# MoE expert loop: one gather per expert, a smaller slot-position table, and a per-bank handover of the final sums

A Trainium2 kernel in raw Bass, reviewed for correctness before it was run.

## The reference

~~~python
import jax, jax.numpy as jnp
from jax import lax
import numpy as np
D_MODEL = 1024
BATCH = 1
SEQ = 256
DEPTH = 1
D_MIX = D_MODEL
D_ATTN = D_MIX // 2
HEAD_DIM_ATTN = 64
N_HEADS_ATTN = D_ATTN // HEAD_DIM_ATTN
D_MLSTM = D_MIX - D_ATTN
HEAD_DIM_MLSTM = 128
N_HEADS_MLSTM = D_MLSTM // HEAD_DIM_MLSTM
IN_SPLITS = (D_ATTN, 2 * D_ATTN, 3 * D_ATTN, 3 * D_ATTN + D_MLSTM, 3 * D_ATTN + 2 * D_MLSTM,
             3 * D_ATTN + 3 * D_MLSTM, 3 * D_ATTN + 3 * D_MLSTM + N_HEADS_MLSTM)
D_IN = 3 * D_ATTN + 3 * D_MLSTM + 2 * N_HEADS_MLSTM
DILATED_BRANCHES = ((128, 1), (512, 4), (2048, 16))
MAX_WINDOW = 2048
Q_BLOCK = 128
CONV_K = 4
MLSTM_CHUNK = 64
N_EXPERTS = 32
TOP_K = 4
D_FF = D_MODEL
SWIGLU_LIMIT = 7.0
SWIGLU_ALPHA = 1.702
EXPERT_BLOCK = 128
EPS = 1e-6
kernel_name = 'hybrid_dilated_attn_mlstm_moe'
def rmsnorm(x, g):
    xf = x.astype(jnp.float32)
    y = xf * lax.rsqrt(jnp.mean(xf * xf, axis=-1, keepdims=True) + EPS)
    return (y * g.astype(jnp.float32)).astype(x.dtype)
def alibi_slopes(n):
    return jnp.exp2(-8.0 * jnp.arange(1, n + 1, dtype=jnp.float32) / n)
def dilated_sliding_attention(q, k, v, slopes):
    B, H, S, Dh = q.shape
    pad = ((0, 0), (0, 0), (MAX_WINDOW, 0), (0, 0))
    k_pad = jnp.pad(k, pad)
    v_pad = jnp.pad(v, pad)
    n_blocks = S // Q_BLOCK
    def query_block(blk):
        t0 = blk * Q_BLOCK
        qb = lax.dynamic_slice_in_dim(q, t0, Q_BLOCK, axis=2)
        pos = t0 + jnp.arange(Q_BLOCK)
        outs, lses = [], []
        for window, dil in DILATED_BRANCHES:
            dist = dil * jnp.arange(window // dil + 1)
            kpos = pos[:, None] - dist[None, :]
            idx = (kpos + MAX_WINDOW).reshape(-1)
            kg = jnp.take(k_pad, idx, axis=2).reshape(B, H, Q_BLOCK, -1, Dh)
            vg = jnp.take(v_pad, idx, axis=2).reshape(B, H, Q_BLOCK, -1, Dh)
            s = jnp.einsum('bhqd,bhqnd->bhqn', qb, kg).astype(jnp.float32)
            s = s - slopes[:, None, None] * dist.astype(jnp.float32)
            s = jnp.where(kpos >= 0, s, -jnp.inf)
            m = jnp.max(s, axis=-1, keepdims=True)
            p = jnp.exp(s - m)
            denom = jnp.sum(p, axis=-1)
            o = jnp.einsum('bhqn,bhqnd->bhqd', p, vg.astype(jnp.float32)) / denom[..., None]
            outs.append(o)
            lses.append(m[..., 0] + jnp.log(denom))
        w = jax.nn.softmax(jnp.stack(lses), axis=0)
        return jnp.einsum('rbhq,rbhqd->bhqd', w, jnp.stack(outs))
    o = lax.map(query_block, jnp.arange(n_blocks))
    return jnp.moveaxis(o, 0, 2).reshape(B, H, S, Dh).astype(q.dtype)
def mlstm_chunkwise(q, k, v, i_pre, f_pre):
    B, NH, S, DH = q.shape
    L = MLSTM_CHUNK
    nc = S // L
    def chunks(t):
        return jnp.moveaxis(t.astype(jnp.float32).reshape(B, NH, nc, L, *t.shape[3:]), 2, 0)
    log_f = jax.nn.log_sigmoid(f_pre.astype(jnp.float32))
    causal = jnp.tril(jnp.ones((L, L), dtype=bool))
    def step(carry, inp):
        C, n, m = carry
        qc, kc, vc, ic, lfc = inp
        b = jnp.cumsum(lfc, axis=-1)
        log_d = jnp.where(causal, b[..., :, None] - b[..., None, :] + ic[..., None, :], -jnp.inf)
        log_inter = b + m[..., None]
        m_t = jnp.maximum(log_inter, jnp.max(log_d, axis=-1))
        d = jnp.exp(log_d - m_t[..., None])
        inter = jnp.exp(log_inter - m_t)
        s = jnp.einsum('bhtd,bhsd->bhts', qc, kc) * d
        num = jnp.einsum('bhts,bhse->bhte', s, vc) + inter[..., None] * jnp.einsum('bhtd,bhde->bhte', qc, C)
        den = jnp.sum(s, axis=-1) + inter * jnp.einsum('bhtd,bhd->bht', qc, n)
        h = num / jnp.maximum(jnp.abs(den), jnp.exp(-m_t))[..., None]
        b_last = b[..., -1]
        log_w = b_last[..., None] - b + ic
        m_new = jnp.maximum(b_last + m, jnp.max(log_w, axis=-1))
        w = jnp.exp(log_w - m_new[..., None])
        decay = jnp.exp(b_last + m - m_new)
        C_new = decay[..., None, None] * C + jnp.einsum('bhs,bhsd,bhse->bhde', w, kc, vc)
        n_new = decay[..., None] * n + jnp.einsum('bhs,bhsd->bhd', w, kc)
        return (C_new, n_new, m_new), h
    init = (jnp.zeros((B, NH, DH, DH), jnp.float32), jnp.zeros((B, NH, DH), jnp.float32),
            jnp.zeros((B, NH), jnp.float32))
    _, hs = lax.scan(step, init, (chunks(q), chunks(k), chunks(v), chunks(i_pre), chunks(log_f)))
    return jnp.moveaxis(hs, 0, 2).reshape(B, NH, S, DH)
def moe_ffn(h, w_router, b_router, w_gate_up, b_gate_up, w_down, b_down):
    B, S, D = h.shape
    T = B * S
    A = T * TOP_K
    xf = h.reshape(T, D)
    logits = jnp.dot(xf, w_router).astype(jnp.float32) + b_router.astype(jnp.float32)
    top_v, top_e = lax.top_k(logits, TOP_K)
    gates = jax.nn.softmax(top_v, axis=-1)
    flat_e = top_e.reshape(A)
    order = jnp.argsort(flat_e).astype(jnp.int32)
    sizes = jnp.bincount(flat_e, length=N_EXPERTS)
    starts = jnp.cumsum(sizes) - sizes
    psizes = (sizes + EXPERT_BLOCK - 1) // EXPERT_BLOCK * EXPERT_BLOCK
    pends = jnp.cumsum(psizes)
    pstarts = pends - psizes
    e_sorted = flat_e[order]
    dest = pstarts[e_sorted] + (jnp.arange(A) - starts[e_sorted])
    n_blocks = -(-A // EXPERT_BLOCK) + N_EXPERTS
    n_slots = n_blocks * EXPERT_BLOCK
    slot_assign = jnp.full((n_slots,), A, jnp.int32).at[dest].set(order)
    slot_token = slot_assign // TOP_K
    slot_gate = jnp.concatenate([gates.reshape(A), jnp.zeros((1,), jnp.float32)])[slot_assign]
    block_expert = jnp.minimum(jnp.searchsorted(pends, jnp.arange(n_blocks) * EXPERT_BLOCK, side='right'),
                               N_EXPERTS - 1)
    x_ext = jnp.concatenate([xf, jnp.zeros((1, D), xf.dtype)], axis=0)
    def expert_block(args):
        tok, e = args
        xb = x_ext[tok]
        gu = jnp.dot(xb, w_gate_up[e]) + b_gate_up[e]
        gate = jnp.minimum(gu[:, :D_FF], SWIGLU_LIMIT)
        up = jnp.clip(gu[:, D_FF:], -SWIGLU_LIMIT, SWIGLU_LIMIT)
        act = gate * jax.nn.sigmoid(SWIGLU_ALPHA * gate) * (up + 1.0)
        return jnp.dot(act, w_down[e]) + b_down[e]
    ys = lax.map(expert_block, (slot_token.reshape(n_blocks, EXPERT_BLOCK), block_expert))
    ys = ys.reshape(n_slots, D) * slot_gate[:, None].astype(ys.dtype)
    out = jax.ops.segment_sum(ys, slot_token, num_segments=T + 1)[:T]
    return out.reshape(B, S, D)
def setup_inputs(seed: int = 0) -> dict:
    key = jax.random.key(seed)
    ks = jax.random.split(key, 20)
    def nrm(k, shape, scale):
        return scale * jax.random.normal(k, shape, jnp.float32)
    L = DEPTH
    return {
        'x': nrm(ks[0], (BATCH, SEQ, D_MODEL), 1.0),
        'norm1_g': 1.0 + nrm(ks[1], (L, D_MODEL), 0.1),
        'w_in': nrm(ks[2], (L, D_MODEL, D_IN), D_MODEL ** -0.5),
        'q_norm_g': 1.0 + nrm(ks[3], (L, HEAD_DIM_ATTN), 0.1),
        'k_norm_g': 1.0 + nrm(ks[4], (L, HEAD_DIM_ATTN), 0.1),
        'conv_w': nrm(ks[5], (L, CONV_K, D_MLSTM), CONV_K ** -0.5),
        'conv_b': nrm(ks[6], (L, D_MLSTM), 0.02),
        'w_mq': nrm(ks[7], (L, N_HEADS_MLSTM, HEAD_DIM_MLSTM, HEAD_DIM_MLSTM), HEAD_DIM_MLSTM ** -0.5),
        'w_mk': nrm(ks[8], (L, N_HEADS_MLSTM, HEAD_DIM_MLSTM, HEAD_DIM_MLSTM), HEAD_DIM_MLSTM ** -0.5),
        'b_igate': nrm(ks[9], (L, N_HEADS_MLSTM), 0.1),
        'b_fgate': jnp.linspace(3.0, 6.0, N_HEADS_MLSTM)[None, :] + nrm(ks[10], (L, N_HEADS_MLSTM), 0.1),
        'mh_norm_g': 1.0 + nrm(ks[11], (L, N_HEADS_MLSTM, HEAD_DIM_MLSTM), 0.1),
        'w_out': nrm(ks[12], (L, D_MIX, D_MODEL), D_MIX ** -0.5),
        'norm2_g': 1.0 + nrm(ks[13], (L, D_MODEL), 0.1),
        'w_router': nrm(ks[14], (L, D_MODEL, N_EXPERTS), D_MODEL ** -0.5),
        'b_router': nrm(ks[15], (L, N_EXPERTS), 0.01),
        'w_gate_up': nrm(ks[16], (L, N_EXPERTS, D_MODEL, 2 * D_FF), D_MODEL ** -0.5),
        'b_gate_up': nrm(ks[17], (L, N_EXPERTS, 2 * D_FF), 0.02),
        'w_down': nrm(ks[18], (L, N_EXPERTS, D_FF, D_MODEL), D_FF ** -0.5),
        'b_down': nrm(ks[19], (L, N_EXPERTS, D_MODEL), 0.02),
    }
def reference(x, norm1_g, w_in, q_norm_g, k_norm_g, conv_w, conv_b, w_mq, w_mk, b_igate, b_fgate,
              mh_norm_g, w_out, norm2_g, w_router, b_router, w_gate_up, b_gate_up, w_down, b_down):
    B, S, _ = x.shape
    slopes = alibi_slopes(N_HEADS_ATTN)
    def heads(t, nh, dh):
        return t.reshape(B, S, nh, dh).transpose(0, 2, 1, 3)
    for l in range(DEPTH):
        h = rmsnorm(x, norm1_g[l])
        z = jnp.einsum('bsd,de->bse', h, w_in[l])
        q_a, k_a, v_a, x_m, v_m, o_m, i_pre, f_pre = jnp.split(z, IN_SPLITS, axis=-1)
        qa = rmsnorm(heads(q_a, N_HEADS_ATTN, HEAD_DIM_ATTN), q_norm_g[l]) * (HEAD_DIM_ATTN ** -0.5)
        ka = rmsnorm(heads(k_a, N_HEADS_ATTN, HEAD_DIM_ATTN), k_norm_g[l])
        va = heads(v_a, N_HEADS_ATTN, HEAD_DIM_ATTN)
        attn = dilated_sliding_attention(qa, ka, va, slopes)
        attn = attn.transpose(0, 2, 1, 3).reshape(B, S, D_ATTN).astype(x.dtype)
        xp = jnp.pad(x_m, ((0, 0), (CONV_K - 1, 0), (0, 0)))
        xc = conv_b[l] + xp[:, 0:S, :] * conv_w[l, 0]
        for j in range(1, CONV_K):
            xc = xc + xp[:, j:j + S, :] * conv_w[l, j]
        xc = jax.nn.silu(xc).reshape(B, S, N_HEADS_MLSTM, HEAD_DIM_MLSTM)
        qm = jnp.einsum('bshd,hde->bhse', xc, w_mq[l])
        km = jnp.einsum('bshd,hde->bhse', xc, w_mk[l]) * (HEAD_DIM_MLSTM ** -0.5)
        vm = heads(v_m, N_HEADS_MLSTM, HEAD_DIM_MLSTM)
        ig = (i_pre + b_igate[l]).transpose(0, 2, 1)
        fg = (f_pre + b_fgate[l]).transpose(0, 2, 1)
        hm = mlstm_chunkwise(qm, km, vm, ig, fg)
        hm = rmsnorm(hm, mh_norm_g[l][:, None, :])
        hm = hm.transpose(0, 2, 1, 3).reshape(B, S, D_MLSTM).astype(x.dtype)
        mlstm_out = jax.nn.sigmoid(o_m) * hm
        mixed = jnp.concatenate([attn, mlstm_out], axis=-1)
        x = x + jnp.einsum('bse,ed->bsd', mixed, w_out[l])
        x = x + moe_ffn(rmsnorm(x, norm2_g[l]), w_router[l], b_router[l], w_gate_up[l], b_gate_up[l],
                        w_down[l], b_down[l])
    return x
_drawn_inputs = setup_inputs
def setup_inputs(seed=0):
    import zlib
    import numpy as np
    out = dict(_drawn_inputs(seed))
    spreads = {}
    factors = {'b_igate': 64.0, 'b_gate_up': 5.54, 'b_down': 6.461}
    for name, (base, spread) in spreads.items():
        noise = np.random.default_rng([zlib.crc32(name.encode()), seed]).standard_normal(out[name].shape)
        drawn = base * np.exp(spread * noise) if base else spread * noise
        out[name] = __import__('jax').numpy.asarray(drawn.astype(out[name].dtype))
    for name, factor in factors.items():
        out[name] = (out[name] * factor).astype(out[name].dtype)
    return out
~~~

## The kernel before

This version passed the check below.

Parts that the change does not touch are left out, as marked.

~~~python
from contextlib import ExitStack
import numpy as np
import concourse.bass as bass
from concourse import mybir
F32 = mybir.dt.float32
BF16 = mybir.dt.bfloat16
I32 = mybir.dt.int32
U32 = mybir.dt.uint32
ALU = mybir.AluOpType
ACT = mybir.ActivationFunctionType
AX = mybir.AxisListType
P = 128
SEQ = 256
D = 1024
T = SEQ // P
KD = D // P
HALF = D // 2
BANK = 512
HA, DA = 8, 64
HM, DM = 4, 128
TAPS = 4
NE, TOPK = 32, 4
FF = D
CAP = 64
LAST = 4
ACC = (2, 3, 4, 5)
TURN = (0, 1, 6, 7)
ROUNDS = SEQ // CAP
LIMIT, ALPHA = 7.0, 1.702
EPS = 1e-6
MASKED = -1e30
NOWHERE = -1000.0
SW = P + SEQ
WINS = 4
WARM = (12, 2, 3, 12, 2, 6)
# ... lines 36 to 45 left out
def layer_kernel(nc, x, norm1_g, w_in, q_norm_g, k_norm_g, conv_w, conv_b, w_mq, w_mk, b_igate, b_fgate,
                 mh_norm_g, w_out, norm2_g, w_router, b_router, w_gate_up, b_gate_up, w_down, b_down,
                 attn_bias, out):
    with ExitStack() as ctx:
        def sb(name, shape, dt=F32):
            return ctx.enter_context(nc.sbuf_tensor(name, shape, dt))
        def sem(name):
            return ctx.enter_context(nc.semaphore(name))
# ... lines 54 to 71 left out
        PADW = SEQ + TAPS - 1
# ... lines 73 to 142 left out
        top_f = sb("top_f", [P, T, TOPK])
        nv0 = sb("nv0", [P, T])
        gate4 = sb("gate4", [P, T, TOPK])
        gsum = sb("gsum", [P, T])
        eq, eqg = (mix_flat[:, i * T * TOPK * NE:(i + 1) * T * TOPK * NE].rearrange("p (t j e) -> p t j e", t=T, j=TOPK)
                   for i in range(2))
        mask = sb("mask", [P, T, NE])
        gate = sb("gate", [P, T, NE])
        gate_t = attn_tmp[0:NE, 2 * BANK:2 * BANK + SEQ]
        pos = sb("pos", [P, T, NE + 1])
        pmax = sb("pmax", [P, 1])
        pm1 = sb("pm1", [1, 1])
        flag = sb("flag", [1, 1], I32)
        pick = sb("pick", [P, T, CAP], BF16)
        pickg = attn_tmp[:, 2 * BANK + SEQ:3 * BANK].rearrange("p (t n) -> p t n", t=T)
        bank = [ctx.enter_context(nc.psum_tensor(f"bank{i}", [P, BANK], F32)) for i in range(8)]
        ld_x = [sem(f"ld_x{t}") for t in range(T)]
        ld_g1 = sem("ld_g1")
        ld_vec = sem("ld_vec")
# ... lines 162 to 173 left out
        pool_step = sem("pool_step")
        consts = sem("consts")
        dve_step = sem("dve_step")
        act_step = sem("act_step")
# ... lines 178 to 289 left out
        BLOCKS = [0, HALF, 3 * HALF, 2 * HALF, 4 * HALF, 5 * HALF]
# ... lines 291 to 295 left out
        def _(sp):
# ... lines 297 to 346 left out
            for j in range(4):
                load_d(0, j)
            def weights(base):
                def next_gu(n, e, u):
                    sp.wait_ge(brow_used, n - 1)
# ... lines 352 to 355 left out
                def next_d(n, e):
                    for j in range(4):
                        sp.wait_ge(d_used, 4 * (n - 1) + j + 1)
                        load_d(e, j)
                with sp.Fori(0, (NE - LAST) // 2 - 1) as i:
                    for u in range(2):
                        e = 2 * i + 2 + u
                        next_gu(base + e, e, u)
                        next_d(base + e - 1, e - 1)
                first = NE - LAST
                next_gu(base + first, first, 0)
                next_d(base + first - 1, first - 1)
                next_d(base + first, first)
                for e in range(first + 1, NE):
                    next_gu(base + e, e, e % 2)
                    next_d(base + e, e)
            weights(0)
            more = overflow(sp)
            with sp.If(more > 0):
                with sp.Fori(1, ROUNDS) as r:
                    base = r * NE
                    for u in range(2):
                        sp.wait_ge(brow_used, base + u - 1)
                        load_brow(u, u)
                        for k in range(KD):
                            sp.wait_ge(gu_used, KD * (base + u - 2) + k + 1)
                            load_gu(u, u, k)
                    for j in range(4):
                        sp.wait_ge(d_used, 4 * (base - 1) + j + 1)
                        load_d(0, j)
                    weights(base)
            for t in range(T):
                for c in range(2):
# ... lines 389 to 393 left out
        def _(pool):
            pool.memset(ident[:, :], 0.0).then_inc(pool_step, 1)
            pool.memset(ones[:, :], 1.0).then_inc(pool_step, 1)
            pool.iota(slot_i[:, :].rearrange("p (d n) -> p d n", d=2), pattern=[[0, 2], [1, CAP]], base=0,
                      channel_multiplier=0).then_inc(pool_step, 1)
            pool.wait_ge(pool_step, 3)
            pool.affine_select(out=ident[:, :], in_=ident[:, :], compare_op=ALU.not_equal, fill=1.0, base=0,
                               pattern=[[-1, P]], channel_multiplier=1).then_inc(consts, 1)
            pool.affine_select(out=before[:, :], in_=ones[:, :], compare_op=ALU.is_gt, fill=0.0, base=0,
                               pattern=[[1, P]], channel_multiplier=-1).then_inc(consts, 1)
            pool.tensor_copy(slot[:, :], slot_i[:, :]).then_inc(consts, 1)
            pool.memset(xm[:, :, 0:TAPS - 1], 0.0).then_inc(consts, 1)
            pool.memset(vm[:, :, :, DM:DM + 1], 1.0).then_inc(consts, 1)
            pool.memset(ones_r, 1.0).then_inc(consts, 1)
            pool.memset(pos[:, :, NE:NE + 1], NOWHERE).then_inc(consts, 1)
            pool.wait_ge(x_turned, 4)
            pool.memset(sel, 0.0).then_inc(pool_step, 1)
            pool.wait_ge(pool_step, 4)
            pool.affine_select(out=sel, in_=sel, compare_op=ALU.not_equal, fill=1.0, base=0,
                               pattern=[[-1, HM], [0, P]], channel_multiplier=1).then_inc(consts, 1)
            for h in range(HM):
                pool.wait_ge(m_exp, h + 1)
                diag = e_m[:, h, :].rearrange("p (b n) -> p b n", b=3)[:, 0:3:2, :]
                pool.affine_select(out=diag, in_=diag, compare_op=ALU.is_ge, fill=0.0, base=0,
                                   pattern=[[0, 2], [1, P]], channel_multiplier=-1).then_inc(m_sel, 1)
            for t, n in ((0, D), (1, HALF)):
                pool.wait_ge(hi_ready, t + 1)
                pool.wait_ge(h2_norm, t + 1)
                pool.tensor_tensor(hn[:, t, 0:n], hn[:, t, 0:n], parts[:, t, 0, 0:n], ALU.subtract).then_inc(rest_1, 1)
                pool.wait_ge(mid_ready, t + 1)
                pool.tensor_tensor(parts[:, t, 2, 0:n], hn[:, t, 0:n], parts[:, t, 1, 0:n], ALU.subtract).then_inc(lo_ready, 1)
        @block.scalar
        def _(act_e):
# ... lines 427 to 447 left out
                    act.activation(sq[:, t, :], bank[n][:, :], ACT.Square).then_inc(qk_sq, 1)
            for s in range(2):
                act.wait_ge(qk_ms, 2 * s + 2)
                act.activation(rsqk[:, s], ssqk[:, s], ACT.Ln, scale=1.0 / DA, bias=eps[:, 0:1]).then_inc(act_step, 1)
                act.wait_ge(act_step, 3 + s)
                act.activation(rsqk[:, s], rsqk[:, s], ACT.Exp, scale=-0.5).then_inc(qk_rs, 1)
            for i in range(2):
                act.wait_ge(z_xm, i + 1)
                if i == 0:
                    act.wait_ge(consts, 7)
                act.activation(xm[:, 2 * i:2 * i + 2, TAPS - 1:PADW], bank[6 + i][:, :].rearrange("p (h n) -> p h n", h=2),
                               ACT.Copy).then_inc(xm_read, 1)
            act.wait_ge(f_neg, 1)
            act.activation(rows_l, rows_l, ACT.Exp).then_inc(act_step, 1)
            act.wait_ge(act_step, 5)
            act.activation(rows_l, rows_l, ACT.Ln, bias=1.0).then_inc(f_log, 1)
            act.wait_ge(conv_ready, HM)
            act.activation(sig_c, conv, ACT.Sigmoid).then_inc(conv_sig, 1)
            act.preload_act_table_set("natural_log_exp_and_others")
# ... lines 467 to 485 left out
            for h in range(HA + 2):
# ... lines 487 to 494 left out
                if h in (3, 5, 7, 9):
                    mixed_a((h - 3) // 2)
                if h >= 2 and h % 2 == 0 and h <= 8:
                    n = h // 2 - 1
                    act.wait_ge(z_fill, n + 1)
# ... lines 500 to 571 left out
            act.activation(gate_t, bank[6][0:NE, 0:SEQ], ACT.Copy).then_inc(bank6_read, 1)
            def expert(n, u):
                act.wait_ge(slots_turned, n + 1)
                act.activation(s_sb[:, u, :], bank[6][:, 0:SEQ], ACT.Copy).then_inc(slots_ready, 1)
# ... lines 576 to 581 left out
                act.activation(y_sb, bank[6][:, :], ACT.Copy).then_inc(bank6_read, 1)
            with act.Fori(0, NE // 2) as i:
                for u in range(2):
                    expert(2 * i + u, u)
            more = overflow(act)
            with act.If(more > 0):
                with act.Fori(NE // 2, ROUNDS * NE // 2) as i:
                    for u in range(2):
                        expert(2 * i + u, u)
        @block.vector
        def _(dve):
            steps = [0]
            def step(ins):
                steps[0] += 1
                ins.then_inc(dve_step, 1)
# ... lines 597 to 599 left out
            for t in range(T):
                dve.wait_ge(x_rs, t + 1)
                dve.tensor_scalar(hn[:, t, :], xres[:, t, :], rs1[:, t:t + 1], None, ALU.mult).then_inc(x_norm, 1)
            dve.wait_ge(g1_turned, 1)
            dve.tensor_copy(vec[:, R_G1:R_G1 + KD], bank[0][:, 0:KD]).then_inc(g1_ready, 1)
# ... lines 605 to 612 left out
            for s in range(2):
                for t in range(T):
                    dve.wait_ge(qk_sq, 2 * s + t + 1)
                    dve.tensor_reduce(ssqk[:, s, t, :], sq[:, t, :].rearrange("p (h n) -> p h n", h=HA), AX.X,
                                      ALU.add).then_inc(qk_ms, 1)
                if s == 0:
                    continue
# ... lines 620 to 626 left out
            dve.wait_ge(z_if, T)
            dve.tensor_copy(if_c, bank[4][:, 0:T * 2 * HM].rearrange("p (t s h) -> p t s h", t=T, s=2)).then_inc(if_copied, 1)
            dve.wait_ge(vec_turned, 1)
            step(dve.tensor_copy(vec[:, KD:ROWS], bank[5][:, KD:ROWS]))
            settle()
            step(dve.tensor_scalar(qkg[:, 0:1], vec[:, R_QG:R_QG + 1], float(DA) ** -0.5, None, ALU.mult))
            dve.tensor_copy(qkg[:, 1:2], vec[:, R_KG:R_KG + 1]).then_inc(vec_ready, 1)
            dve.wait_ge(if_turned, 1)
            dve.wait_ge(ld_small, 16 * 2)
            dve.wait_ge(consts, 7)
            step(dve.tensor_scalar(rows_f, bank[4][0:HM, SEQ:2 * SEQ], bif[:, 1:2], None, ALU.add))
            step(dve.tensor_scalar(rows_i, bank[4][0:HM, 0:SEQ], bif[:, 0:1], None, ALU.add))
            settle()
            dve.scalar_tensor_tensor(out=rows_l, in0=rows_f, scalar=-1.0, in1=rows_f, op0=ALU.mult, op1=ALU.min).then_inc(f_neg, 1)
            dve.wait_ge(xm_read, 2)
            for j in range(TAPS):
                for h in range(HM):
                    tap = vec[:, R_CW + j * HM + h:R_CW + j * HM + h + 1]
                    if j == 0:
                        step(dve.tensor_scalar(conv[:, h, :], xm[:, h, 0:SEQ], tap, vec[:, R_CB + h:R_CB + h + 1],
                                               ALU.mult, ALU.add))
                    else:
                        ins = dve.scalar_tensor_tensor(out=conv[:, h, :], in0=xm[:, h, j:j + SEQ], scalar=tap,
                                                       in1=conv[:, h, :], op0=ALU.mult, op1=ALU.add)
                        if j < TAPS - 1:
                            step(ins)
                        else:
                            ins.then_inc(conv_ready, 1)
                if j < TAPS - 1:
                    settle()
            dve.wait_ge(f_log, 1)
            step(dve.scalar_tensor_tensor(out=rows_f, in0=rows_f, scalar=0.0, in1=rows_l, op0=ALU.min, op1=ALU.subtract))
            settle()
            step(dve.tensor_tensor_scan(rows_b, ones_r, rows_f, 0.0, ALU.mult, ALU.add))
            settle()
            step(dve.tensor_tensor(rows_i, rows_i, rows_b, ALU.subtract))
            settle()
            step(dve.tensor_tensor_scan(rows_a[:, :], ones_r, rows_i, 0.0, ALU.mult, ALU.max))
            settle()
            dve.scalar_tensor_tensor(out=rows_l, in0=rows_b, scalar=-1.0, in1=rows_a[:, :], op0=ALU.mult,
                                     op1=ALU.subtract).then_inc(rows_ready, 1)
            def softmax(h):
# ... lines 669 to 673 left out
                for t in range(T):
                    lo, hi = (0, P) if t == 0 else (P, SW)
                    step(dve.tensor_tensor_reduce(out=p_a[:, h % 2, lo:hi], in0=bank[4 + h % 2][:, lo:hi],
                                                  in1=bias_a[:, h, lo:hi], scale=1.0, scalar=MASKED, op0=ALU.add,
                                                  op1=ALU.max, accum_out=mx[:, h, t:t + 1]))
                settle()
                dve.tensor_scalar(nmx[:, h, :], mx[:, h, :], -1.0, None, ALU.mult).then_inc(s_max, 1)
            def normalise(h):
                dve.wait_ge(s_exp, 2 * h + 2)
                step(dve.reciprocal(rden[:, h, :], den[:, h, :]))
                settle()
                for t in range(T):
                    lo, hi = (0, P) if t == 0 else (P, SW)
                    dve.tensor_scalar(p_a[:, h % 2, lo:hi], p_a[:, h % 2, lo:hi], rden[:, h, t:t + 1], None,
                                      ALU.mult).then_inc(p_ready, 1)
            def decay(h):
                a_bc = bank[6 + h // 2][:, (h % 2) * SEQ:(h % 2 + 1) * SEQ]
                dve.tensor_scalar(e_m[:, h, 0:SEQ], a_bc, acol[:, 0, 0, h:h + 1], 0.0, ALU.subtract, ALU.max)\
                    .then_inc(m_arg1, 1)
                dve.wait_ge(m_arg1, h + 1)
                dve.tensor_scalar(e_m[:, h, SEQ:SW], a_bc[:, P:SEQ], acol[:, 0, 1, h:h + 1], 0.0,
                                  ALU.subtract, ALU.max).then_inc(m_arg, 1)
            def weighed(h):
                dve.wait_ge(m_scores, h + 1)
# ... lines 698 to 729 left out
            settle()
            step(dve.tensor_tensor(dm[:, :, :], rm[:, :, :], rm[:, :, :], ALU.mult))
            settle()
            dve.wait_ge(m_ss, T * HM)
            dve.tensor_tensor(ssm[:, :, :], ssm[:, :, :], dm[:, :, :], ALU.mult).then_inc(m_ms, 1)
            dve.wait_ge(m_rs, 1)
            step(dve.tensor_tensor(rm[:, :, :], rm[:, :, :], rsm[:, :, :], ALU.mult))
            settle()
            dve.wait_ge(om_sig, 1)
# ... lines 739 to 743 left out
            def add_x(t, c):
                dve.wait_ge(mixed, 2 * t + c + 1)
                xs = xres[:, t, c * BANK:(c + 1) * BANK]
                dve.tensor_tensor(xs, bank[ACC[2 * t + c]][:, :], xs, ALU.add).then_inc(x1_ready, 1)
            def sum_x(t):
                dve.wait_ge(x1_ss, 2 * t + 2)
                dve.tensor_tensor(ss2[:, t:t + 1], ss2h[:, t, 0:1], ss2h[:, t, 1:2], ALU.add).then_inc(ss2_sum, 1)
            def norm_x(t):
                dve.wait_ge(x1_rs, t + 1)
                dve.tensor_scalar(hn[:, t, :], xres[:, t, :], rs2[:, t:t + 1], None, ALU.mult).then_inc(h2_norm, 1)
            def turned_1(i):
                dve.wait_ge(h2_turned, 3 + i)
# ... lines 756 to 769 left out
            for t in range(T):
                dve.wait_ge(logits, t + 1)
                dve.wait_ge(x1_rs, t + 1)
                step(dve.scalar_tensor_tensor(out=lg[:, t, :], in0=bank[ACC[t]][:, 0:NE], scalar=rs2[:, t:t + 1],
                                              in1=br[:, :], op0=ALU.mult, op1=ALU.add))
                if t == 0:
                    norm_x(1)
            for t in range(T):
                dve.wait_ge(dve_step, steps[0] - 1 + t)
                dve.max(top_v[:, t, :], lg[:, t, :]).then_inc(top_max, 1)
            dve.wait_ge(top_max, 1)
            step(dve.max_index(top_i[:, 0, :], top_v[:, 0, :], lg[:, 0, :]))
            dve.wait_ge(top_max, 2)
            step(dve.max_index(top_i[:, 1, :], top_v[:, 1, :], lg[:, 1, :]))
            dve.tensor_scalar(nv0[:, :], top_v[:, :, 0], -1.0, None, ALU.mult).then_inc(top_ready, 1)
            dve.wait_ge(hi_ready, T)
            dve.wait_ge(h2_norm, T)
            dve.tensor_tensor(hn[:, 1, HALF:D], hn[:, 1, HALF:D], parts[:, 1, 0, HALF:D], ALU.subtract).then_inc(rest_half, 1)
            settle()
            step(dve.tensor_copy(top_f[:, :, :], top_i[:, :, 0:TOPK]))
            settle()
            step(dve.tensor_tensor(eq, expert_no.unsqueeze(1).unsqueeze(1).broadcast_to([P, T, TOPK, NE]),
                                   top_f[:, :, :].unsqueeze(3).broadcast_to([P, T, TOPK, NE]), ALU.is_equal))
            settle()
            dve.tensor_reduce(mask[:, :, :], eq.rearrange("p t j e -> p t e j"), AX.X, ALU.add).then_inc(mask_ready, 1)
            dve.wait_ge(top_exp, T)
            step(dve.reciprocal(gsum[:, :], gsum[:, :]))
            settle()
            step(dve.tensor_tensor(gate4[:, :, :], gate4[:, :, :], gsum[:, :].unsqueeze(2).broadcast_to([P, T, TOPK]), ALU.mult))
            settle()
            step(dve.tensor_tensor(eqg, eq, gate4[:, :, :].unsqueeze(3).broadcast_to([P, T, TOPK, NE]), ALU.mult))
            settle()
            dve.tensor_reduce(gate[:, :, :], eqg.rearrange("p t j e -> p t e j"), AX.X, ALU.add).then_inc(gates_ready, 1)
            dve.wait_ge(mid_ready, T)
            dve.wait_ge(rest_half, 1)
            dve.tensor_tensor(parts[:, 1, 2, HALF:D], hn[:, 1, HALF:D], parts[:, 1, 1, HALF:D], ALU.subtract).then_inc(lo_half, 1)
            dve.wait_ge(ranks, 1)
            dve.wait_ge(mask_ready, 1)
            step(dve.scalar_tensor_tensor(out=pos[:, :, 0:NE], in0=bank[0][:, 0:T * NE].rearrange("p (t n) -> p t n", t=T),
                                          scalar=-NOWHERE, in1=mask[:, :, :], op0=ALU.add, op1=ALU.mult))
            settle()
            step(dve.tensor_scalar(pos[:, :, 0:NE], pos[:, :, 0:NE], NOWHERE, None, ALU.add))
            settle()
            dve.tensor_reduce(pmax[:, :], pos[:, :, 0:NE], AX.XY, ALU.max).then_inc(pmax_ready, 1)
            def take(e):
                for t in range(T):
                    ins = dve.tensor_scalar(pick[:, t, :], slot[:, 0:CAP], pos[:, t, bass.ds(e, 1)], None, ALU.is_equal)
                ins.then_inc(picked, 1)
            dve.wait_ge(gates_ready, 1)
            take(0)
            dve.wait_ge(pmax_turned, 1)
            step(dve.tensor_reduce(pm1[:, :], bank[0][0:1, 0:P], AX.X, ALU.max))
            settle()
            dve.tensor_scalar(flag[:, :], pm1[:, :], float(CAP), None, ALU.is_ge).then_inc(flag_ready, 1)
            dve.engine_nop().then_inc(gu_read, 1)
            def gained():
                return dve.tensor_tensor(xe_t, bank[7][:, :].rearrange("p (k n) -> p k n", k=KD),
                                         vec[:, R_G2:R_G2 + KD].unsqueeze(2).broadcast_to([P, KD, CAP]), ALU.mult)
            def expert(e, n, g):
                dve.wait_ge(gathered, g + 1)
                take(e + 1)
                for t in range(T):
                    ins = dve.tensor_scalar(pickg[:, t, :], slot[:, :], pos[:, t, bass.ds(e, 1)],
                                            gate[:, t, bass.ds(e, 1)], ALU.is_equal, ALU.mult)
                ins.then_inc(pickg_ready, 1)
                dve.wait_ge(gu_used, KD * n + KD)
                dve.tensor_scalar(gate_c, bank[0][:, :], LIMIT, None, ALU.min).then_inc(gate_cut, 1)
                dve.tensor_scalar(up_c, bank[1][:, :], LIMIT, -LIMIT, ALU.min, ALU.max).then_inc(gu_read, 1)
                dve.wait_ge(gate_cut, n + 1)
                dve.wait_ge(gu_read, n + 2)
                dve.scalar_tensor_tensor(out=act, in0=up_c, scalar=1.0, in1=gate_c, op0=ALU.add, op1=ALU.mult).then_inc(act_half, 1)
                dve.wait_ge(act_half, n + 1)
                dve.wait_ge(sig_ready, n + 1)
                dve.tensor_tensor(act, act, sig_g, ALU.mult).then_inc(act_ready, 1)
                dve.wait_ge(gathered, g + 2)
                gained().then_inc(xe_ready, 1)
            dve.wait_ge(gathered, 1)
            gained().then_inc(xe_ready, 1)
            with dve.Fori(0, NE) as e:
                expert(e, e, e)
            more = overflow(dve)
            with dve.If(more > 0):
                with dve.Fori(1, ROUNDS) as r:
                    dve.wait_ge(pickg_ready, NE * r)
                    dve.wait_ge(picked, (NE + 1) * r)
                    dve.tensor_scalar(pos[:, :, :], pos[:, :, :], -float(CAP), None, ALU.add).then_inc(moved, 1)
                    dve.wait_ge(moved, r)
                    take(0)
                    dve.wait_ge(gathered, (NE + 1) * r + 1)
                    gained().then_inc(xe_ready, 1)
                    with dve.Fori(0, NE) as e:
                        expert(e, r * NE + e, r * (NE + 1) + e)
            for t in range(T):
                for c in range(2):
                    dve.wait_ge(acc_final, t + 1)
                    xs = xres[:, t, c * BANK:(c + 1) * BANK]
                    dve.tensor_tensor(xs, bank[ACC[2 * t + c]][:, :], xs, ALU.add).then_inc(x_final, 1)
        @block.tensor
        def _(pe):
            def keep_warm(n):
                for _ in range(n):
                    pe.matmul(bank[1][:, 0:P], ones[:, :], ident[:, :], start=True, stop=True)
            pe.wait_ge(consts, 1)
            keep_warm(WARM[0])
            for t in range(T):
# ... lines 875 to 940 left out
            def score(h):
# ... lines 942 to 946 left out
                for t in range(T):
                    lo, hi = (0, P) if t == 0 else (P, SW)
                    mm = pe.matmul(bank[4 + h % 2][:, lo:hi], qk_t[r:r + DA, 0, h // 2, t * P:(t + 1) * P],
                                   qk_t[r:r + DA, 1, h // 2, 0:(t + 1) * P], start=True, stop=True)
                mm.then_inc(scores, 1)
            def turn_p(h):
# ... lines 953 to 956 left out
            def attend(j):
# ... lines 958 to 964 left out
                for r in range(2):
                    at = (2 * j + r) * DA
                    pe.matmul(dst[r * DA:(r + 1) * DA, :], v_a[:, 0, at:at + DA], pt_a[:, r, 0:SEQ], start=True, stop=False,
                              skip_group_check=True)
                for r in range(2):
                    at = (2 * j + r) * DA
                    pe.matmul(dst[r * DA:(r + 1) * DA, P:SEQ], v_a[:, 1, at:at + DA], pt_a[:, r, SEQ:SW],
                              start=False, stop=True, skip_group_check=True).then_inc(o_ready, 1)
            def fill(i):
                b, t, q = 4 + i // 8, (i // 4) % 2, i % 4
# ... lines 975 to 984 left out
            def m_score(h):
# ... lines 986 to 989 left out
                s_b = bank[6 + h % 2]
                pe.matmul(s_b[:, 0:SEQ], km_t[:, h, 0:P], qm_t[:, h, :], start=True, stop=True)
                pe.matmul(s_b[:, SEQ:SW], km_t[:, h, P:SEQ], qm_t[:, h, P:SEQ], start=True, stop=True).then_inc(m_scores, 1)
            def m_sum(h):
                if h == 0:
# ... lines 995 to 997 left out
                g = e_m[:, h, :]
                pe.matmul(bank[h // 2][:, at:at + DM + 1], g[:, 0:P], vm[:, 0, h, :], start=True, stop=True)
                dst = bank[6 + h // 2][:, at:at + DM + 1]
                pe.matmul(dst, g[:, P:SEQ], vm[:, 0, h, :], start=True, stop=False)
                pe.matmul(dst, g[:, SEQ:SW], vm[:, 1, h, :], start=False, stop=True).then_inc(m_num, 1)
            for h in range(HA + 2):
                if h < HA:
# ... lines 1005 to 1008 left out
                        pe.wait_ge(rows_ready, 1)
                        for s, rows in ((0, rows_i), (1, rows_l)):
                            for t in range(T):
                                at = (s * T + t) * HM
                                mm = pe.transpose(bank[2][:, at:at + HM], rows[:, t * P:(t + 1) * P], ident[0:HM, 0:HM])
                        mm.then_inc(cols_turned, 1)
                        fill(0)
                    fill(2 * h + 1)
                if h == 0:
                    pe.wait_ge(consts, 8)
                    pe.wait_ge(xm_read, 2)
                    for m in range(HM):
                        mm = pe.matmul(bank[6 + m // 2][:, (m % 2) * SEQ:(m % 2 + 1) * SEQ], sel[:, m, :], rows_a[:, :],
                                       start=True, stop=True)
                    mm.then_inc(a_spread, 1)
                if h in (3, 4):
                    if h == 3:
                        pe.wait_ge(ld_wm, 32)
                        pe.wait_ge(xc_ready, 1)
# ... lines 1028 to 1030 left out
                    for m in range(HM):
                        mm = pe.matmul(bank[6 + m // 2][:, (m % 2) * SEQ:(m % 2 + 1) * SEQ], (wmq, wmk)[h - 3][:, m, :],
                                       xc[:, m, :], start=True, stop=True)
                        if m % 2:
                            mm.then_inc(qkm, 1)
                if h == 5:
                    m_score(0)
                    m_score(1)
                if h >= 3 and h % 2:
                    attend((h - 3) // 2)
                if 1 <= h <= HA:
# ... lines 1042 to 1091 left out
            pe.wait_ge(mask_ready, 1)
            pe.matmul(bank[0][:, 0:NE], before[:, :], mask[:, 0, :], start=True, stop=True)
            pe.matmul(bank[0][:, NE:2 * NE], ones[:, :], mask[:, 0, :], start=True, stop=False)
            pe.matmul(bank[0][:, NE:2 * NE], before[:, :], mask[:, 1, :], start=False, stop=True).then_inc(ranks, 1)
            keep_warm(WARM[4])
            pe.wait_ge(gates_ready, 1)
            for t in range(T):
                mm = pe.transpose(bank[6][0:NE, t * P:(t + 1) * P], gate[:, t, :], ident[:, :])
            mm.then_inc(gate_turned, 1)
            pe.wait_ge(pmax_ready, 1)
            pe.transpose(bank[0][0:1, 0:P], pmax[:, :], ident[:, :]).then_inc(pmax_turned, 1)
            def gather(g):
                pe.wait_ge(picked, g + 1)
                for k in range(KD):
                    for t in range(T):
                        for i in range(3):
                            mm = pe.matmul(bank[7][:, k * CAP:(k + 1) * CAP], parts[:, t, i, k * P:(k + 1) * P], pick[:, t, :],
                                           start=(t + i == 0), stop=(t == T - 1 and i == 2))
                mm.then_inc(gathered, 1)
            keep_warm(WARM[5])
            pe.wait_ge(lo_ready, 2)
            pe.wait_ge(lo_half, 1)
            gather(0)
            def start_sum(t):
                if t == 0:
# ... lines 1117 to 1119 left out
                    pe.wait_ge(top_max, T)
                for c in range(2):
                    mm = pe.matmul(bank[ACC[2 * t + c]][:, :], gate_t[:, t * P:(t + 1) * P], bdn[:, c * BANK:(c + 1) * BANK],
                                   start=True, stop=False, skip_group_check=True)
                if t == T - 1:
                    mm.then_inc(y_spread, 1)
            def spread(n, u, t, done=None):
                pe.wait_ge(bank6_read, n + 2)
                for c in range(2):
                    mm = pe.matmul(bank[ACC[2 * t + c]][:, :], s_sb[c * CAP:(c + 1) * CAP, u, t * P:(t + 1) * P],
                                   y_sb[c * CAP:(c + 1) * CAP, :], start=False, stop=False, skip_group_check=True)
                if done:
                    mm.then_inc(done, 1)
                elif t == T - 1:
                    mm.then_inc(y_spread, 1)
            def expert(n, g, u, times, meanwhile=None):
                pe.wait_ge(gu_read, n + 1)
                pe.wait_ge(ld_brow[u], 16 * times + 16)
                for i in range(4):
                    h, c = i // 2, i % 2
                    mm = pe.matmul(bank[h][c * CAP:(c + 1) * CAP, :], ones[32 * i:32 * i + 1, 0:CAP],
                                   brow[32 * i:32 * i + 1, u, :], start=True, stop=False, skip_group_check=True)
                mm.then_inc(brow_used, 1)
                pe.wait_ge(xe_ready, g + 1)
                for k in range(KD):
                    pe.wait_ge(ld_gu[u * KD + k], 16 * times + 16)
                    for h in range(2):
                        for c in range(2):
                            at = h * FF + c * BANK
                            mm = pe.matmul(bank[h][c * CAP:(c + 1) * CAP, :], xe_t[:, k, :], gu[:, u, k, at:at + BANK],
                                           start=False, stop=(k == KD - 1), skip_group_check=True)
                    mm.then_inc(gu_used, 1)
                pe.wait_ge(pickg_ready, n + 1)
                pe.wait_ge(bank6_read, n + 1)
                for t in range(T):
                    mm = pe.transpose(bank[6][:, t * P:(t + 1) * P], pickg[:, t, :], ident[:, :])
                mm.then_inc(slots_turned, 1)
                gather(g + 1)
                if meanwhile:
                    meanwhile(0)
                else:
                    spread(n - 1, 1 - u, 0)
                pe.wait_ge(act_ready, n + 1)
                pe.wait_ge(slots_ready, n + 1)
                for k in range(4):
                    mm = pe.transpose(bank[6][:, k * P:(k + 1) * P], act[:, k * P:(k + 1) * P], ident[:, :])
                mm.then_inc(act_turned, 1)
                if meanwhile:
                    meanwhile(1)
                else:
                    spread(n - 1, 1 - u, 1)
                pe.wait_ge(act_t_ready, n + 1)
                for k in range(KD):
                    if k % 2 == 0:
                        pe.wait_ge(ld_d[k // 2], 16 * n + 16)
                    at = (k % 4) * P + (k // 4) * CAP
                    for c in range(2):
                        mm = pe.matmul(bank[6][c * CAP:(c + 1) * CAP, :], act_t[:, at:at + CAP], dn[:, k, c * BANK:(c + 1) * BANK],
                                       start=(k == 0), stop=(k == KD - 1), skip_group_check=True)
                    if k % 2:
                        mm.then_inc(d_used, 1)
            def experts(r, meanwhile=None):
                n, g, times = r * NE, r * (NE + 1), r * (NE // 2)
                expert(n, g, 0, times, meanwhile)
                with pe.Fori(0, NE // 2 - 1) as i:
                    expert(n + 2 * i + 1, g + 2 * i + 1, 1, times + i)
                    expert(n + 2 * i + 2, g + 2 * i + 2, 0, times + i + 1)
                expert(n + NE - 1, g + NE - 1, 1, times + NE // 2 - 1)
            experts(0, start_sum)
            more = overflow(pe)
            with pe.If(more > 0):
                with pe.Fori(1, ROUNDS) as r:
                    gather(r * (NE + 1))
                    experts(r)
                pe.wait_ge(bank6_read, ROUNDS * NE + 1)
            for t in range(T):
                spread(NE - 1, 1, t, acc_final)
_INS = ['x', 'norm1_g', 'w_in', 'q_norm_g', 'k_norm_g', 'conv_w', 'conv_b', 'w_mq', 'w_mk', 'b_igate', 'b_fgate',
        'mh_norm_g', 'w_out', 'norm2_g', 'w_router', 'b_router', 'w_gate_up', 'b_gate_up', 'w_down', 'b_down']
def kernel(**inputs):
    import concourse.bacc as _bacc
    from concourse.bass_utils import run_bass_kernel_spmd as _run
    nc = _bacc.Bacc("TRN2", target_bir_lowering=False, num_devices=1, dynamic_dma_scratch_size=1024)
    arrays, args = {}, []
    given = [(name, np.ascontiguousarray(inputs[name])) for name in _INS] + [("attn_bias", attention_bias())]
    for name, a in given:
        arrays[f"in_{name}"] = a
        args.append(nc.dram_tensor(f"in_{name}", a.shape, mybir.dt.from_np(a.dtype), kind="ExternalInput").ap())
    args.append(nc.dram_tensor("out", (1, SEQ, D), F32, kind="ExternalOutput").ap())
# ... lines 1209 to 1212 left out
~~~

## The change

Each round of 32 experts used to gather 33 times. The 33rd gather served a dummy expert whose column in `pos` was preset to `NOWHERE`. The change peels off the last expert of a round so that it neither picks nor gathers ahead, drops the dummy column with its Pool memset, and lets one index `n` count experts and gathers alike. The closing accumulation also signals after each PSUM bank, so the residual add of one bank can start while the next bank is still being finished.

~~~diff
--- before.py
+++ after.py
@@ -148,9 +148,9 @@
                    for i in range(2))
         mask = sb("mask", [P, T, NE])
         gate = sb("gate", [P, T, NE])
         gate_t = attn_tmp[0:NE, 2 * BANK:2 * BANK + SEQ]
-        pos = sb("pos", [P, T, NE + 1])
+        pos = sb("pos", [P, T, NE])
         pmax = sb("pmax", [P, 1])
         pm1 = sb("pm1", [1, 1])
         flag = sb("flag", [1, 1], I32)
         pick = sb("pick", [P, T, CAP], BF16)
@@ -404,9 +404,8 @@
             pool.tensor_copy(slot[:, :], slot_i[:, :]).then_inc(consts, 1)
             pool.memset(xm[:, :, 0:TAPS - 1], 0.0).then_inc(consts, 1)
             pool.memset(vm[:, :, :, DM:DM + 1], 1.0).then_inc(consts, 1)
             pool.memset(ones_r, 1.0).then_inc(consts, 1)
-            pool.memset(pos[:, :, NE:NE + 1], NOWHERE).then_inc(consts, 1)
             pool.wait_ge(x_turned, 4)
             pool.memset(sel, 0.0).then_inc(pool_step, 1)
             pool.wait_ge(pool_step, 4)
             pool.affine_select(out=sel, in_=sel, compare_op=ALU.not_equal, fill=1.0, base=0,
@@ -453,9 +452,9 @@
                 act.activation(rsqk[:, s], rsqk[:, s], ACT.Exp, scale=-0.5).then_inc(qk_rs, 1)
             for i in range(2):
                 act.wait_ge(z_xm, i + 1)
                 if i == 0:
-                    act.wait_ge(consts, 7)
+                    act.wait_ge(consts, 6)
                 act.activation(xm[:, 2 * i:2 * i + 2, TAPS - 1:PADW], bank[6 + i][:, :].rearrange("p (h n) -> p h n", h=2),
                                ACT.Copy).then_inc(xm_read, 1)
             act.wait_ge(f_neg, 1)
             act.activation(rows_l, rows_l, ACT.Exp).then_inc(act_step, 1)
@@ -632,9 +631,9 @@
             step(dve.tensor_scalar(qkg[:, 0:1], vec[:, R_QG:R_QG + 1], float(DA) ** -0.5, None, ALU.mult))
             dve.tensor_copy(qkg[:, 1:2], vec[:, R_KG:R_KG + 1]).then_inc(vec_ready, 1)
             dve.wait_ge(if_turned, 1)
             dve.wait_ge(ld_small, 16 * 2)
-            dve.wait_ge(consts, 7)
+            dve.wait_ge(consts, 6)
             step(dve.tensor_scalar(rows_f, bank[4][0:HM, SEQ:2 * SEQ], bif[:, 1:2], None, ALU.add))
             step(dve.tensor_scalar(rows_i, bank[4][0:HM, 0:SEQ], bif[:, 0:1], None, ALU.add))
             settle()
             dve.scalar_tensor_tensor(out=rows_l, in0=rows_f, scalar=-1.0, in1=rows_f, op0=ALU.mult, op1=ALU.min).then_inc(f_neg, 1)
@@ -804,14 +803,14 @@
             dve.wait_ge(rest_half, 1)
             dve.tensor_tensor(parts[:, 1, 2, HALF:D], hn[:, 1, HALF:D], parts[:, 1, 1, HALF:D], ALU.subtract).then_inc(lo_half, 1)
             dve.wait_ge(ranks, 1)
             dve.wait_ge(mask_ready, 1)
-            step(dve.scalar_tensor_tensor(out=pos[:, :, 0:NE], in0=bank[0][:, 0:T * NE].rearrange("p (t n) -> p t n", t=T),
+            step(dve.scalar_tensor_tensor(out=pos[:, :, :], in0=bank[0][:, 0:T * NE].rearrange("p (t n) -> p t n", t=T),
                                           scalar=-NOWHERE, in1=mask[:, :, :], op0=ALU.add, op1=ALU.mult))
             settle()
-            step(dve.tensor_scalar(pos[:, :, 0:NE], pos[:, :, 0:NE], NOWHERE, None, ALU.add))
-            settle()
-            dve.tensor_reduce(pmax[:, :], pos[:, :, 0:NE], AX.XY, ALU.max).then_inc(pmax_ready, 1)
+            step(dve.tensor_scalar(pos[:, :, :], pos[:, :, :], NOWHERE, None, ALU.add))
+            settle()
+            dve.tensor_reduce(pmax[:, :], pos[:, :, :], AX.XY, ALU.max).then_inc(pmax_ready, 1)
             def take(e):
                 for t in range(T):
                     ins = dve.tensor_scalar(pick[:, t, :], slot[:, 0:CAP], pos[:, t, bass.ds(e, 1)], None, ALU.is_equal)
                 ins.then_inc(picked, 1)
@@ -824,11 +823,12 @@
             dve.engine_nop().then_inc(gu_read, 1)
             def gained():
                 return dve.tensor_tensor(xe_t, bank[7][:, :].rearrange("p (k n) -> p k n", k=KD),
                                          vec[:, R_G2:R_G2 + KD].unsqueeze(2).broadcast_to([P, KD, CAP]), ALU.mult)
-            def expert(e, n, g):
-                dve.wait_ge(gathered, g + 1)
-                take(e + 1)
+            def expert(e, n, last=False):
+                dve.wait_ge(gathered, n + 1)
+                if not last:
+                    take(e + 1)
                 for t in range(T):
                     ins = dve.tensor_scalar(pickg[:, t, :], slot[:, :], pos[:, t, bass.ds(e, 1)],
                                             gate[:, t, bass.ds(e, 1)], ALU.is_equal, ALU.mult)
                 ins.then_inc(pickg_ready, 1)
@@ -840,29 +840,31 @@
                 dve.scalar_tensor_tensor(out=act, in0=up_c, scalar=1.0, in1=gate_c, op0=ALU.add, op1=ALU.mult).then_inc(act_half, 1)
                 dve.wait_ge(act_half, n + 1)
                 dve.wait_ge(sig_ready, n + 1)
                 dve.tensor_tensor(act, act, sig_g, ALU.mult).then_inc(act_ready, 1)
-                dve.wait_ge(gathered, g + 2)
+                if not last:
+                    dve.wait_ge(gathered, n + 2)
+                    gained().then_inc(xe_ready, 1)
+            def experts(base):
+                dve.wait_ge(gathered, base + 1)
                 gained().then_inc(xe_ready, 1)
-            dve.wait_ge(gathered, 1)
-            gained().then_inc(xe_ready, 1)
-            with dve.Fori(0, NE) as e:
-                expert(e, e, e)
+                with dve.Fori(0, NE - 1) as e:
+                    expert(e, base + e)
+                expert(NE - 1, base + NE - 1, last=True)
+            experts(0)
             more = overflow(dve)
             with dve.If(more > 0):
                 with dve.Fori(1, ROUNDS) as r:
-                    dve.wait_ge(pickg_ready, NE * r)
-                    dve.wait_ge(picked, (NE + 1) * r)
+                    base = r * NE
+                    dve.wait_ge(pickg_ready, base)
+                    dve.wait_ge(picked, base)
                     dve.tensor_scalar(pos[:, :, :], pos[:, :, :], -float(CAP), None, ALU.add).then_inc(moved, 1)
                     dve.wait_ge(moved, r)
                     take(0)
-                    dve.wait_ge(gathered, (NE + 1) * r + 1)
-                    gained().then_inc(xe_ready, 1)
-                    with dve.Fori(0, NE) as e:
-                        expert(e, r * NE + e, r * (NE + 1) + e)
+                    experts(base)
             for t in range(T):
                 for c in range(2):
-                    dve.wait_ge(acc_final, t + 1)
+                    dve.wait_ge(acc_final, 2 * t + c + 1)
                     xs = xres[:, t, c * BANK:(c + 1) * BANK]
                     dve.tensor_tensor(xs, bank[ACC[2 * t + c]][:, :], xs, ALU.add).then_inc(x_final, 1)
         @block.tensor
         def _(pe):
@@ -1014,9 +1016,9 @@
                         mm.then_inc(cols_turned, 1)
                         fill(0)
                     fill(2 * h + 1)
                 if h == 0:
-                    pe.wait_ge(consts, 8)
+                    pe.wait_ge(consts, 7)
                     pe.wait_ge(xm_read, 2)
                     for m in range(HM):
                         mm = pe.matmul(bank[6 + m // 2][:, (m % 2) * SEQ:(m % 2 + 1) * SEQ], sel[:, m, :], rows_a[:, :],
                                        start=True, stop=True)
@@ -1099,10 +1101,10 @@
                 mm = pe.transpose(bank[6][0:NE, t * P:(t + 1) * P], gate[:, t, :], ident[:, :])
             mm.then_inc(gate_turned, 1)
             pe.wait_ge(pmax_ready, 1)
             pe.transpose(bank[0][0:1, 0:P], pmax[:, :], ident[:, :]).then_inc(pmax_turned, 1)
-            def gather(g):
-                pe.wait_ge(picked, g + 1)
+            def gather(n):
+                pe.wait_ge(picked, n + 1)
                 for k in range(KD):
                     for t in range(T):
                         for i in range(3):
                             mm = pe.matmul(bank[7][:, k * CAP:(k + 1) * CAP], parts[:, t, i, k * P:(k + 1) * P], pick[:, t, :],
@@ -1125,23 +1127,25 @@
                     mm.then_inc(y_spread, 1)
             def spread(n, u, t, done=None):
                 pe.wait_ge(bank6_read, n + 2)
                 for c in range(2):
+                    if done and c:
+                        mm.then_inc(done, 1)
                     mm = pe.matmul(bank[ACC[2 * t + c]][:, :], s_sb[c * CAP:(c + 1) * CAP, u, t * P:(t + 1) * P],
                                    y_sb[c * CAP:(c + 1) * CAP, :], start=False, stop=False, skip_group_check=True)
                 if done:
                     mm.then_inc(done, 1)
                 elif t == T - 1:
                     mm.then_inc(y_spread, 1)
-            def expert(n, g, u, times, meanwhile=None):
+            def expert(n, u, times, meanwhile=None, last=False):
                 pe.wait_ge(gu_read, n + 1)
                 pe.wait_ge(ld_brow[u], 16 * times + 16)
                 for i in range(4):
                     h, c = i // 2, i % 2
                     mm = pe.matmul(bank[h][c * CAP:(c + 1) * CAP, :], ones[32 * i:32 * i + 1, 0:CAP],
                                    brow[32 * i:32 * i + 1, u, :], start=True, stop=False, skip_group_check=True)
                 mm.then_inc(brow_used, 1)
-                pe.wait_ge(xe_ready, g + 1)
+                pe.wait_ge(xe_ready, n + 1)
                 for k in range(KD):
                     pe.wait_ge(ld_gu[u * KD + k], 16 * times + 16)
                     for h in range(2):
                         for c in range(2):
@@ -1153,9 +1157,10 @@
                 pe.wait_ge(bank6_read, n + 1)
                 for t in range(T):
                     mm = pe.transpose(bank[6][:, t * P:(t + 1) * P], pickg[:, t, :], ident[:, :])
                 mm.then_inc(slots_turned, 1)
-                gather(g + 1)
+                if not last:
+                    gather(n + 1)
                 if meanwhile:
                     meanwhile(0)
                 else:
                     spread(n - 1, 1 - u, 0)
@@ -1178,19 +1183,19 @@
                                        start=(k == 0), stop=(k == KD - 1), skip_group_check=True)
                     if k % 2:
                         mm.then_inc(d_used, 1)
             def experts(r, meanwhile=None):
-                n, g, times = r * NE, r * (NE + 1), r * (NE // 2)
-                expert(n, g, 0, times, meanwhile)
+                n, times = r * NE, r * (NE // 2)
+                expert(n, 0, times, meanwhile)
                 with pe.Fori(0, NE // 2 - 1) as i:
-                    expert(n + 2 * i + 1, g + 2 * i + 1, 1, times + i)
-                    expert(n + 2 * i + 2, g + 2 * i + 2, 0, times + i + 1)
-                expert(n + NE - 1, g + NE - 1, 1, times + NE // 2 - 1)
+                    expert(n + 2 * i + 1, 1, times + i)
+                    expert(n + 2 * i + 2, 0, times + i + 1)
+                expert(n + NE - 1, 1, times + NE // 2 - 1, last=True)
             experts(0, start_sum)
             more = overflow(pe)
             with pe.If(more > 0):
                 with pe.Fori(1, ROUNDS) as r:
-                    gather(r * (NE + 1))
+                    gather(r * NE)
                     experts(r)
                 pe.wait_ge(bank6_read, ROUNDS * NE + 1)
             for t in range(T):
                 spread(NE - 1, 1, t, acc_final)
~~~

## The check

The check is the build for the chip, then a run in the instruction-level simulator with its race detector on. The run must end, and the outputs must be finite and agree with the reference within bounds. The ways it can end:

A. it passes
B. a data race: two accesses to the same memory (SBUF, PSUM or DRAM) that nothing orders, a PSUM bank conflict among them
C. a semaphore race: a wait that different increments can meet, or an increment or clear that is not ordered with a wait and can change what the wait sees
D. deadlock or hang: instructions wait on each other for ever, whether the build finds the cycle, the simulator stops, or the run times out
E. NaN or inf turns up in an output or on the way
F. wrong values: finite, but they differ from the reference by more than the check allows
G. a read of memory that was never written or still holds another tile's data, or an access out of bounds
H. the build refuses the kernel: no space, an operand or instruction that the hardware rules do not allow, or a check of the builder such as low-precision accumulation
I. the chip stops the program with an error

## The review, before the run

**Counts of `picked`, `gathered` and `xe_ready`, the riskiest part.**
- In round 0, `take(0)` gives `picked`=1 and PE's `gather(0)` gives `gathered`=1. `experts(0)` waits for that, and `gained()` gives `xe_ready`=1.
- DVE loop trips e=0..30 each call `take(e + 1)`, so `picked` ends at 32. Each trip also waits `gathered >= n + 2` and raises `xe_ready` to n+2, ending at 32.
- PE calls `gather(n + 1)` in experts 0..30, waiting `picked >= n + 2`, so `gathered` ends at 32.
- Expert 31 on PE needs `xe_ready >= 32`, `pickg_ready >= 32` and `gu_read >= 32`. DVE's expert 30 supplies the first and third. DVE's peeled expert needs only `gathered >= 32` to supply the second. There is no cycle.
- In round r, base=32r. DVE waits `picked >= base`, and `take(0)` gives base+1. PE's `gather(r * NE)` waits for base+1, and `experts(base)` waits `gathered >= base + 1`. Both engines agree.

**Buffers the dropped gather might have protected.**
- `pick`: `take(0)` of the next round overwrites it. The last reader is gather base-1, and the peeled DVE expert has waited `gathered >= base`. Safe.
- `bank[7]`: `gather(r * NE)` overwrites it. Its last reader is the `gained()` that gave `xe_ready`=base, which PE waited for in the previous expert. Safe.
- `xe_t`: the next round's `gained()` follows `dve.wait_ge(gu_used, KD * n + KD)` of the peeled expert. Safe.
- `pickg`: expert 32 overwrites it after `gathered >= 33`. PE issues that gather after the transposes of expert 31. Safe.
- `pos`: only DVE touches it now. The subtraction waits for `pickg_ready` and `picked` at base, and `moved` orders the next `take(0)`. Safe.
- `bank[6]`, `s_sb`, `y_sb` and `act` take none of their visible ordering from the removed gather; `bank6_read`, `slots_ready` and `act_turned` are unchanged.

**`consts`.** Pool now increments for `ident`, `before`, `slot`, `xm`, `vm` and `ones_r`, making 6, and `sel` is the 7th. ACT and DVE wait for 6, which covers `xm`, `slot` and `ones_r`. PE waits for 7, which is exactly `sel`. Waiting for 8 would now hang, but no such wait is visible. Some lines are left out, so a stale wait there is the main residual doubt.

**Final sum.** In `spread` with `done`, the c=0 matmul gets its increment at the start of trip c=1, and the c=1 matmul gets its own after the loop. `acc_final` therefore takes 1, 2, 3, 4 for banks 2, 3, 4, 5. DVE waits `2 * t + c + 1` and reads `bank[ACC[2 * t + c]]`, so the value and the bank match. DVE may read bank 2 while PE writes bank 3. These are different banks, so the collision described on the Trainium skill's PSUM page does not arise. That skill's TensorE page says matmuls complete in program order, so value 1 can only mean the c=0 matmul. `mm` is bound before its early use because `done and c` is false at c=0.

**Indices and reads.** `pos` is `[P, T, NE]`. The loop is `Fori(0, NE - 1)`, so `e + 1` is at most 31, and the peeled expert uses static index 31. The two `pos` writes cover all 32 columns before any read, with `settle()` between them. `tensor_reduce(..., AX.XY)` still sees a three-dimensional operand. Shapes match `mask` and the rearranged `bank[0]`.

**Calls and arithmetic.** PE calls `expert(n, 0, times, meanwhile)` in the new parameter order, and `last` is passed by name. `base + e` with an int base uses the same arithmetic as PE's existing `n + 2 * i + 1`.

**Numerics.** The dropped gather fed no expert's output; every used product is unchanged.

Least trusted: the renumbering of `consts`, since it is a global count and parts of four engines' code are not visible.

A 92%, B 2%, C 1%, D 2%, E 0.3%, F 1%, G 0.5%, H 1%, I 0.2%

Forecast: A

## The result

The version passed the check.

## Which parts matter

Each of these was run through the same check:

- the change without its part at lines 457 to 813 (from `act.wait_ge(consts, 7)`) of the kernel before: passed the check
- the change without its part at lines 828 to 854 (from `def expert(e, n, g):`) of the kernel before: was refused by the build ("IndexError: For AP AP { tensor: Py(0x7fc88e140ea0), offset: Int(0), ap: BoxedI64Pairs([[64, 128], [32, 2], [1, 32]]), const_val: None, runtime_checks: RuntimeChecks(None), dep_tracking_offset: None }, index DynSlice(start=RuntimeValue(val=BinaryOp(left=RuntimeValue(val=RegisterHandles(handles=(RegisterHandle(name="DVE_DVE___fori_1704_i_snap_1707", engine=DVE),)), min_val=0, max_val=31, guaranteed_mod_val=0, out_of_modulus=1), right=RuntimeValue(val=1, min_val=1, max_val=1, guaranteed_mod_val=0, out_of_modulus=1), op=add), min_val=1, max_val=32, guarantee")
- the change without its part at lines 858 to 1104 (from `dve.wait_ge(gathered, (NE + 1) * r + 1)`) of the kernel before: was refused by the build ("ValueError: Cannot take boolean of RuntimeValue at compile time! Try & or | instead /   line 1217, in kernel: layer_kernel(nc, *args) /   line 590, in layer_kernel: @block.vector")

## Why

The change holds because four renumberings agree with each other. The runs decide part of this, and counting decides the rest.

**The narrower `pos` and the peeled expert.** `pos` has 32 columns. `take(e + 1)` reads column `e + 1`, the loop is `Fori(0, NE - 1)`, and e is at most 30. The largest index is therefore 31, and `expert(NE - 1, base + NE - 1, last=True)` skips `take`.

The run without the part at lines 828 to 854 keeps the old DVE expert. The build refused it with an `IndexError` on an access pattern whose last extent is 32 and an index with `max_val=32`. A narrow table with the full loop is therefore caught by the builder's range check.

**The signature of DVE's `expert`.** The third parameter changed from a gather number to `last`. The run without lines 858 to 1104 keeps the old call `expert(e, r * NE + e, r * (NE + 1) + e)`, which puts a loop value into `last`. `if not last` then fails with "Cannot take boolean of RuntimeValue at compile time!". The build stopped there, so that run does not show what other old waits in that part, such as `consts, 8` on PE and `acc_final, t + 1` on DVE, would have done.

**Counts of picks and gathers.** In each round `take(0)` plus 31 calls in the loop give 32 increments of `picked`. `gather(r * NE)`, or `gather(0)` in the first round, plus 31 look-ahead gathers give 32 of `gathered`. `gained()` gives 32 of `xe_ready`.

DVE's waits `pickg_ready >= base` and `picked >= base` are met when round r starts. Had `(NE + 1) * r` stayed on the `picked` wait, DVE would need 33 at r=1. Only 32 exist there, and the 33rd comes from the `take(0)` that stands after the wait on the same engine. It would wait for ever (not run).

**Reuse without the dropped gather.** `bank[7]` is free at the start of the next round, because PE waited `xe_ready >= n + 1` for the last expert. `xe_t` is free because the peeled DVE expert waits `gu_used, KD * n + KD`. `pick` is free because that expert first waits `gathered, n + 1`.

**`acc_final`.** At c=1, `mm.then_inc(done, 1)` stands before `mm` is assigned again, so it lands on the c=0 matmul. The values 1 to 4 therefore match `ACC` banks 2 to 5 and the wait `2 * t + c + 1`. With the old `t + 1` and the new increments, DVE would read bank 3 at value 1, while PE may still be writing it: a data race (not run).

**`consts`.** There are seven visible increments, and `sel` is the last. The run without lines 457 to 813 keeps `consts, 7` on ACT and DVE, and it passed. There the two engines wait for `sel` as well, which is later than needed but no cycle. That part's `pos[:, :, 0:NE]` names the same 32 columns. PE's wait is different: a stale 8 has no eighth visible increment to meet it. No run above isolates it.

**Not settled.** Rounds 1 to 3 run only if `more > 0`. Nothing shown says whether the check's data takes that branch, so its counts rest on the tally alone. No timing is shown either.

## On a chip

The final sums let DVE read one PSUM bank while PE writes the next; the Trainium skill's page "PSUM — Partial Sum Buffer" reports accesses to different banks as clean, so this should carry over. Whether the overflow rounds behave on a chip is open, since nothing shown says that the simulated data entered them.

## The review in hindsight

The forecast was right. The step that decided it was the tally of `picked`, `gathered` and `xe_ready` at 32 per round, together with "`e + 1` is at most 31". The `IndexError` run confirms how exactly the smaller table and the peeled loop depend on each other.

The least trust went to the renumbering of `consts` as a whole. The run that left ACT and DVE at 7 passed, so two of the three waits tolerated the old number. By the visible increments, only PE's step from 8 to 7 had no slack. The order of Pool's increments shows this: a stale 7 is still reached, because `sel` is the seventh, while 8 is not.

One real gap: the review counted the overflow rounds but did not say that a passing run need not execute them. `dve.If(more > 0)` makes that branch depend on the data, and the "92%" for a pass therefore says little about those rounds.

## What to carry to other kernels

When a padding trip and its dummy column are removed, check the largest dynamic index of the remaining loop and every caller of a function whose parameters moved; here the build refused a leftover of either kind. After an increment is taken out of a shared counter, compare each wait with the number of increments that can still come before it, not with the final total alone: the stale `consts` waits on ACT and DVE were within that number, only waited longer here and passed, while a wait above it can never be met. Count the trips of a conditional branch by hand, because a passing run need not have entered it.
